# A change to a kernel

A Trainium2 kernel in Tile. Each change is traced through the code before it is run; then its result is given, and at the end why.

## The inputs

From the reference program:

~~~python
D_MODEL = 1024
BATCH = 1
SEQ = 256
DEPTH = 1
CHUNK = 64
Q_BLOCK = 128
SB_HEADS = 8
SB_HEAD_DIM = 64
SB_WIDTH = SB_HEADS * SB_HEAD_DIM
RW_HEADS = 8
RW_HEAD_DIM = 64
RW_WIDTH = RW_HEADS * RW_HEAD_DIM
W_LORA = 64
A_LORA = 64
G_LORA = 128
GN_EPS = RW_HEAD_DIM * 1e-5
N_BRANCH = 2
SB_COLS = 3 * SB_WIDTH
RW_COLS = 3 * RW_WIDTH + W_LORA + A_LORA + G_LORA
GATE_COLS = N_BRANCH * D_MODEL
IN_COLS = SB_COLS + RW_COLS + GATE_COLS
D_FF = ((8 * D_MODEL + 3 * 256 - 1) // (3 * 256)) * 256
RMS_EPS = 1e-6
MEM_LEN = 256
ATT_WIDTH = D_MODEL // 2
HEAD_DIM = 64
N_ATT_HEADS = ATT_WIDTH // HEAD_DIM
CONV_WIDTH = D_MODEL - ATT_WIDTH
CONV_K = 3
DILATED_PATTERNS = ((128, 1), (512, 4), (2048, 16))
N_MEM_HEADS = 4
MEM_HEAD_DIM = D_MODEL // N_MEM_HEADS
D_FF_2 = 4 * D_MODEL
NORM_EPS = 1e-6
NEG_INF = -1e30
IN_COLS_2 = 3 * ATT_WIDTH + 3 * CONV_WIDTH
_drawn_inputs = setup_inputs
def setup_inputs(seed=0):
    out = dict(first_inputs(seed))
    for name, value in second_inputs(seed + 1).items():
        if name != "x":
            out[name + "_2"] = value
    return out
def setup_inputs(seed=0):
    import zlib
    import numpy as np
    out = dict(_drawn_inputs(seed))
    spreads = {}
    factors = {'lnx_b': 4.558,
     'g_mix_2': 6.088,
     'g_attn_out_2': 8.0,
     'g_conv_out_2': 8.0,
     'g_xattn_2': 8.0,
     'g_mem_2': 8.0,
     'g_mlp_2': 7.439,
     'g_final_2': 2.725}
    for name, (base, spread) in spreads.items():
        noise = np.random.default_rng([zlib.crc32(name.encode()), seed]).standard_normal(out[name].shape)
        drawn = base * np.exp(spread * noise) if base else spread * noise
        out[name] = __import__('jax').numpy.asarray(drawn.astype(out[name].dtype))
    for name, factor in factors.items():
        out[name] = (out[name] * factor).astype(out[name].dtype)
    return out
~~~

## The kernel

This version passes the check below. Parts that the changes do not touch are left out, as marked.

~~~python
import math
from contextlib import ExitStack
import concourse.bass as bass
import concourse.tile as tile
from concourse import mybir
from concourse._compat import with_exitstack
F32 = mybir.dt.float32
F32R = mybir.dt.float32r
BF16 = mybir.dt.bfloat16
AF = mybir.ActivationFunctionType
ALU = mybir.AluOpType
AX = mybir.AxisListType
PSUM = bass.MemoryType.PSUM
DRAM = bass.MemoryType.DRAM
P = 128
T = 256
D = 1024
KC = D // P
KS = 4
FFN_FIRST = [("w_ffn_gate", 0), ("w_ffn_up", 0), ("w_ffn_gate", 1), ("w_ffn_up", 1)]
SW = KS * 256
AHEAD = 3
HD = 64
NH = 8
NP = NH // 2
CH = 64
FF = 2816
NEG = -1e30
EPS = 1e-6
PHASE = 192
GN_EPS = HD * 1e-5
VECS = [
# ... lines 33 to 37 left out
VOFF = {}
# ... lines 39 to 42 left out
NVEC = _o
CONSTS = [
# ... lines 45 to 48 left out
COFF = {}
# ... lines 50 to 53 left out
NCST = _o
NRES = COFF["eyeT"][0]
WEIGHTS = {
# ... lines 57 to 61 left out
}
def slabs(rows, cols, width=256):
    out, off, per = [], 0, SW // width
    for c in range(0, cols, width):
        for k in range(0, rows // P, per):
            m = min(per, rows // P - k)
            out.append((off, k, m, c))
            off += P * m * width
    return out
def width(name):
    return 256 if len(WEIGHTS[name]) < 3 else WEIGHTS[name][2]
def blocks(name):
    return -(-(WEIGHTS[name][0] // P) // (SW // width(name)))
class Net:
    def __init__(self, ctx, tc, io):
# ... lines 77 to 82 left out
        pool = lambda name, bufs=1, **k: ctx.enter_context(tc.tile_pool(name=name, bufs=bufs, **k))
        self.keep = pool("keep")
        self.cst = self.keep.tile([P, NRES], F32, name="cst")
        self.vec = self.keep.tile([P, NVEC], F32, name="vec")
        self.small = self.keep.tile([P, 8], F32, name="small")
        self.ones = self.keep.tile([P, P], F32, name="ones")
        self.pr = pool("wraw", 3)
        self.ph = pool("whi", 4)
        self.pl = pool("wlo", 4)
        acts = pool("acts")
        self.shift(acts, PHASE)
        self.xh = acts.tile([P, KC, T], F32R, name="xh")
        self.xl = acts.tile([P, KC, T], F32R, name="xl")
        self.zh = acts.tile([P, NP, T], F32R, name="zh")
        self.zl = acts.tile([P, NP, T], F32R, name="zl")
    def shift(self, pool, bytes_):
        t = pool.tile([P, bytes_ // 4], F32, name="shift")
        self.nc.gpsimd.memset(t[:, 0:1], 0.0)
    def psum(self, ctx, **bufs):
        for k, b in bufs.items():
            p = ctx.enter_context(self.tc.tile_pool(name=f"{k}{b}", bufs=b, space=PSUM, reuse_waits="tile"))
            setattr(self, "p" + k, p)
    def c(self, name):
        o, n = COFF[name]
        return self.cst[:, o:o + n]
    def load_c(self, pool, name):
        o, w = COFF[name]
        t = pool.tile([P, w], F32, name=name)
        self.nc.scalar.dma_start(t, self.io["cst"][:, o:o + w])
        return t
    def v(self, name, i):
        o = VOFF[name] + i
        return self.vec[:, o:o + 1]
    def _chain(self, ins):
        if self.last_table is not None:
            self.tc.add_manual_dep(
                ins.ins, self.last_table.name,
                mybir.DependencyInfo(mybir.DependencyClass.NoSync, mybir.DependencyReason.DATA),
                reason="table order")
        self.last_table = ins.ins
    def table(self, name):
        self._chain(self.nc.scalar.preload_act_table_set(name))
    def act(self, out, in_, func, **k):
        self._chain(self.nc.scalar.activation(out, in_, func, **k))
    def weave(self, steps):
        self.side = iter(steps)
    def unweave(self):
        for _ in self.side:
            pass
        self.side = None
    def plan(self, *items):
        for name, groups in items:
            self.queue += [(name, g * blocks(name) + b) for g in groups for b in range(blocks(name))]
    def plan_together(self, *groups, then=()):
        for b in range(blocks(groups[0][0])):
            if b == 1:
                self.plan(*then)
            self.queue += [(name, g * blocks(name) + b) for name, g in groups]
    def fetch(self, ahead):
        while self.queue and len(self.ready) < ahead:
            name, i = self.queue.pop(0)
            self.ready.append((name, i, self.slab(name, i)))
    def slab(self, name, i):
# ... lines 146 to 148 left out
        raw = self.pr.tile([P, SW], F32, tag="wraw", name="wraw")
        hi = self.ph.tile([P, SW], F32R, tag="whi", name="whi")
        lo = self.pl.tile([P, SW], F32R, tag="wlo", name="wlo")
        nc.sync.dma_start(raw[:, :w], self.io[name][off:off + P * w].rearrange("(p n) -> p n", p=P))
        nc.scalar.copy(hi[:, :w], raw[:, :w])
        nc.vector.tensor_sub(lo[:, :w], raw[:, :w], hi[:, :w].bitcast(F32))
# ... lines 155 to 157 left out
    def group(self, name, g, xh, xl, tok=False, ps=None):
        ps = self.bank() if ps is None else ps
        for b in range(blocks(name)):
            self.block(ps, name, g, b, xh, xl, tok)
        return ps
    def together(self, groups, xh, xl, between=None):
        banks = [self.bank() for _ in groups]
        for b in range(blocks(groups[0][0])):
            if b == 1 and between is not None:
                between()
            for ps, (name, g) in zip(banks, groups):
                self.block(ps, name, g, b, xh, xl, False)
        return banks
    def tokens(self, name, g, xh, xl):
        banks = [self.bank().rearrange("p c t -> p (c t)") for _ in range(2)]
        per, count = blocks(name), WEIGHTS[name][0] // P
        for b in range(per):
            hi, lo, k0, m = self.next_slab(name, g * per + b)
            for t, ps in enumerate(banks):
                tt = slice(t * P, (t + 1) * P)
                for k in range(m):
                    kk = k0 + k
# ... lines 180 to 183 left out
    def next_slab(self, name, i):
        if self.side is not None:
            next(self.side, None)
        self.fetch(AHEAD)
        which, j, slab = self.ready.pop(0)
        assert (which, j) == (name, i), (which, j, name, i)
        return slab
    def bank(self):
        return self.pmm.tile([P, 2, T], F32, tag="mm", name="mm")
    def block(self, ps, name, g, b, xh, xl, tok):
# ... lines 194 to 198 left out
        for c in range(cols):
            cc = slice(c * P, (c + 1) * P)
            for k in range(m):
                for t, (w, a) in enumerate(((hi, xh), (hi, xl), (lo, xh))):
# ... lines 203 to 210 left out
    def ax(self, name):
        return self.pax.tile([P, 512], F32, tag="ax", name=name)
    def sx(self, name):
        return self.psx.tile([P, 512], F32, tag="sx", name=name)
    def zz(self, name):
        return self.pzz.tile([P, 2, 512], F32, tag="zz", name=name)
    def mm(self, out, lhsT, rhs, start=True, stop=True):
        self.nc.tensor.matmul(out, lhsT, rhs, start=start, stop=stop, skip_group_check=True)
    def split(self, src, hi, lo):
        self.nc.scalar.copy(hi, src)
        self.nc.vector.tensor_sub(lo, src, hi.bitcast(F32))
    def rstd(self, pool, src, width, tag, turned=False):
        return self.rstd_sum(pool, [self.squares(pool, src)], width, tag, turned=turned)
    def sumsq(self, pool, s, acc):
        sq = pool.tile([P, 2, T], F32, tag="t2", name="sq", bufs=self.t2)
        self.nc.scalar.activation(sq, s, AF.Square)
        if acc is None:
            return sq
        a2 = pool.tile([P, 2, T], F32, tag="t2", name="sqa", bufs=self.t2)
        self.nc.vector.tensor_add(a2, acc, sq)
        return a2
    def turns(self, ps):
        for i in range(4):
            self.nc.tensor.transpose(ps[:, T + i % 2 * P:T + (i % 2 + 1) * P], self.c("ident"), self.c("ident"))
    def rstd_sum(self, pool, parts, width, tag, square=None, turned=False):
# ... lines 236 to 240 left out
        lg = pool.tile([P, T], F32, tag="t1", name="lg", bufs=1)
        r = pool.tile([P, T], F32, tag=tag, name=tag)
        self.act(lg, ps[:, :T], AF.Ln, bias=self.eps, scale=1.0 / width)
        self.act(r, lg, AF.Exp, scale=-0.5)
        if square is not None:
            self.act(square, lg, AF.Exp, scale=-1.0)
        return r
    def rstd_tok(self, pool, parts, width, square=None, out=None):
        pr = self.ax("rtok")
        for i, p in enumerate(parts):
            for t in range(2):
                self.mm(pr[:, t:t + 1], p[:, t * P:(t + 1) * P], self.ones[:, 0:1],
                        start=i == 0 and t == 0)
        rt = pool.tile([P, 2], F32, name="rt") if out is None else out
        self.act(rt, pr[:, 0:2], AF.Ln, bias=self.eps, scale=1.0 / width)
        if square is not None:
            self.act(square, rt, AF.Exp, scale=-1.0)
        self.act(rt, rt, AF.Exp, scale=-0.5)
        return rt
    def scaled(self, src, gname, hi, lo, first=0):
        for i, s in enumerate(src, first):
            for j in range(2):
                k, g = 2 * i + j, self.v(gname, 2 * i + j)
                self.nc.scalar.activation(hi[:, k, :], s[:, j, :], AF.Copy, scale=g)
                self.nc.vector.scalar_tensor_tensor(lo[:, k, :], s[:, j, :], g, hi[:, k, :].bitcast(F32),
                                                    op0=ALU.mult, op1=ALU.subtract)
    def squares(self, pool, src):
        acc = None
        for s in src:
            acc = self.sumsq(pool, s, acc)
        return self.folded(acc)
    def halves(self, pool, s):
        sq = self.sumsq(pool, s, None)
        return [sq[:, 0, :], sq[:, 1, :]]
    def folded(self, acc):
        self.nc.vector.tensor_add(acc[:, 0, :], acc[:, 0, :], acc[:, 1, :])
        return acc[:, 0, :]
    def normed(self, pool, src, r, gname, hi, lo):
        for i, s in enumerate(src):
            h = pool.tile([P, 2, T], F32, tag="t2", name="nh", bufs=self.t2)
            for j in range(2):
                self.nc.vector.scalar_tensor_tensor(
                    h[:, j, :], s[:, j, :], self.v(gname, 2 * i + j), r, op0=ALU.mult, op1=ALU.mult)
            self.split(h, hi[:, 2 * i:2 * i + 2, :], lo[:, 2 * i:2 * i + 2, :])
def staggered(count, *stages, apart=1):
    n = len(stages)
    for s in range(count + n - 1):
        for k, stage in zip(range(n - 1, -1, -1), stages):
            if 0 <= s - k < count:
                stage(s - k)
        for _ in range(apart):
            yield
def pair(t):
    return t.rearrange("p (o t) -> p o t", o=1).to_broadcast([P, 2, T])
def pairs(t):
    return [t[:, i:i + 2, :] for i in range(0, t.shape[1], 2)]
@with_exitstack
def network(ctx, tc, io, out):
# ... lines 299 to 326 left out
    tmp = ctx.enter_context(tc.tile_pool(name="tmp", bufs=1, reuse_waits="tile"))
    n.psum(ctx, mm=4, ax=4)
    res = ctx.enter_context(tc.tile_pool(name="res", bufs=1, reuse_waits="tile"))
    n.x = res.tile([P, KC, T], F32, name="x")
    nc.scalar.dma_start(n.x.rearrange("p c t -> p (c t)"), io["x"])
    with ExitStack() as mid:
        mem = mid.enter_context(tc.tile_pool(name="mem", bufs=1, reuse_waits="tile"))
        kT = [mem.tile([P, KC, T], F32R, name=f"kT{i}") for i in range(2)]
        vm = [mem.tile([P, 2, D], F32R, name=f"vm{i}") for i in range(2)]
        with tc.tile_pool(name="wide", bufs=1, reuse_waits="tile") as wide:
# ... lines 337 to 346 left out
def first(n):
    nc, tc = n.nc, n.tc
    with ExitStack() as ctx:
        tmp = ctx.enter_context(tc.tile_pool(name="tmp1", bufs=1))
# ... lines 351 to 353 left out
        one = ctx.enter_context(tc.tile_pool(name="one", bufs=1))
        n.shift(one, 608)
        s4 = ctx.enter_context(tc.tile_pool(name="s4", bufs=14))
        dr = ctx.enter_context(tc.tile_pool(name="dr", bufs=1, space=DRAM))
        n.shift(ctx.enter_context(tc.tile_pool(name="gap", bufs=1)), 640)
        def S(name, *shape):
            return s4.tile([P, *(shape or (NP, T))], F32, tag="s4", name=name)
        def B(name, *shape):
            return b4.tile([P, *(shape or (NP, T))], F32, tag="b4", name=name)
        xin = [S("x0"), S("x1")]
        for i in range(2):
            nc.sync.dma_start(xin[i].rearrange("p c t -> p (c t)"), n.io["x"][:, i * 1024:(i + 1) * 1024])
            n.fetch(1)
        nc.scalar.dma_start(n.vec, n.io["vec"])
# ... lines 368 to 370 left out
        xg = start.enter_context(tc.tile_pool(name="xg", bufs=1))
        gh = xg.tile([P, KC, T], F32R, name="gh")
        gl = xg.tile([P, KC, T], F32R, name="gl")
# ... lines 374 to 381 left out
        omu = one.tile([P, 14], F32, name="omu")
        o = VOFF["mu_rw"]
        nc.vector.tensor_scalar(omu, n.vec[:, o:o + 14], -1.0, 1.0, op0=ALU.mult, op1=ALU.add)
        oka = one.tile([P, NP], F32, name="oka")
        o = VOFF["k_a"]
        nc.vector.tensor_scalar(oka, n.vec[:, o:o + NP], -1.0, 1.0, op0=ALU.mult, op1=ALU.add)
        pad = [one.tile([P, 2, 272], F32, tag="pad", name=f"pad{i}", bufs=2) for i in range(2)]
# ... lines 389 to 393 left out
        def shifted(g, dst, d0, scale=None, swapped=False):
# ... lines 395 to 398 left out
            t = pad[g % 2]
            out = dst[:, d0:d0 + 2, :]
            y = tmp.tile([P, 2, T], F32, tag="c2", name="y", bufs=3) if swapped else out
            for c in range(2):
# ... lines 403 to 416 left out
        shifted(0, xs, 0, r)
        nc.sync.dma_start(n.cst, n.io["cst"][:, :NRES])
        nc.sync.dma_start(lora, n.io["lora"])
        nc.sync.dma_start(gup, n.io["g_up"])
        nc.sync.dma_start(w0b, n.io["w0"].rearrange("(o f) -> o f", o=1).to_broadcast([P, 512]))
        kf = S("k")
        shifted(1, kf, 0, r)
# ... lines 424 to 426 left out
        b4 = ctx.enter_context(tc.tile_pool(name="b4", bufs=8))
# ... lines 428 to 430 left out
        for h in range(2):
            ps = n.ax("wraw")
            n.mm(ps, xs[0:64, 0, h * P:(h + 1) * P], lora[0:64, :])
            wr = tmp.tile([P, 512], F32, tag="c2", name="wr", bufs=3)
# ... lines 435 to 454 left out
        EP = s4.tile([P, 4 * NP, CH + 1], F32, tag="rv", name="EP", bufs=3)
        nc.vector.memset(EP[:, :, 0:1], 1.0)
        EN = S("EN")
# ... lines 458 to 472 left out
        pend = one.tile([P, NP, 4], F32, name="pend")
# ... lines 474 to 477 left out
        for i in range(2):
            ps = n.ax("kss")
            ksq = tmp.tile([P, 2, T], F32, tag="c2", name="ksq", bufs=3)
            nc.scalar.activation(ksq, kk[:, 2 * i:2 * i + 2, :], AF.Square)
            n.mm(ps, n.c("blk"), ksq)
            cl = tmp.tile([P, 2, T], F32, tag="c2", name="cl", bufs=3)
# ... lines 484 to 487 left out
        AR = [S(f"AR{h}", NP, 2, P) for h in range(2)]
# ... lines 489 to 501 left out
        KB = [S(f"KB{h}", NP, 2, 2, CH) for h in range(2)]
        RX = [S(f"R{h}", NP, 2, P) for h in range(2)]
        BK = [S(f"BK{h}", NP, 2, P) for h in range(2)]
# ... lines 505 to 520 left out
        rT, vT = (s4.tile([P, NP, T], F32, tag="rv", name=k, bufs=3) for k in "rv")
# ... lines 522 to 533 left out
                                    n.c("ident"))
            nc.scalar.copy(Vt[:, h, :, :], ps.rearrange("p (j s) -> p j s", j=NP))
        bon = S("bon")
        for j in range(NP):
            nc.vector.scalar_tensor_tensor(bon[:, j, :], rT[:, j, :], n.v("r_k", j), k2[:, j, :],
                                           op0=ALU.mult, op1=ALU.mult)
        gb = S("gb")
        for i in range(2):
            ps = n.ax("bonus")
            n.mm(ps, n.c("blk"), bon[:, 2 * i:2 * i + 2, :])
            ps = ps.rearrange("p (c t) -> p c t", c=2)
            for c in range(2):
                nc.vector.tensor_mul(keep(gb[:, 2 * i:2 * i + 2, :], c), keep(ps, c),
                                     swap(vT[:, 2 * i:2 * i + 2, :], c))
        for j in range(NP):
            nc.vector.scalar_tensor_tensor(gb[:, j, :], gb[:, j, :], n.v("lnx_b", j), gT[:, j, :],
                                           op0=ALU.add, op1=ALU.mult)
            nc.scalar.activation(gT[:, j, :], gT[:, j, :], AF.Copy, scale=n.v("lnx_w", j))
        park = dr.tile([2, P, NP * T], F32, name="park")
        flat = lambda t: t.rearrange("p j c -> p (j c)")
        nc.sync.dma_start(park[0], flat(gT))
        nc.sync.dma_start(park[1], flat(gb))
        MG = [[S(f"MG{h}{q}", NP, 2, P) for q in range(2)] for h in range(2)]
        Y0 = S("Y0")
        scrM = dr.tile([2, NH, 4, 32, 32], F32, name="scrM")
        both = lambda c: n.c(c).rearrange("p (o x) -> p o x", o=1).to_broadcast([P, 2, 2 * P])
        for h in range(2):
            for q in range(2):
                pn = [n.ax("mgnh") for _ in range(2)]
                for i in range(2):
                    for c in range(2):
                        cc = slice(64 * c, 64 * c + 64)
                        for r_ in range(2):
                            rr = slice(64 * r_, 64 * r_ + 64)
                            o = pn[r_][:, i * T:(i + 1) * T].rearrange("p (a s) -> p a s", a=2)[:, :, cc]
                            n.mm(o, KB[h][rr, 2 * q + i, c].rearrange("p k s -> p (k s)"),
                                 AR[h][rr, 2 * q + i, :, cc], start=i == 0 and c == 0)
                nh = []
                for r_ in range(2):
                    ps = pn[r_].rearrange("p (i x) -> p i x", i=2)
                    nc.vector.tensor_mul(MG[h][q][:, r_:NP:2].rearrange("p i a s -> p i (a s)"), ps,
                                         both("wmask"))
                    nh.append(tmp.tile([P, 2, 2, P], F32, tag="c2", name="nhm", bufs=3))
                    nc.vector.tensor_mul(nh[r_].rearrange("p i a s -> p i (a s)"), ps, both("kmask"))
                for b in range(4):
                    bb = slice(32 * b, 32 * b + 32)
                    nc.sync.dma_start(scrM[h, 4 * q:4 * q + 4, b].rearrange("u i t -> i u t"),
                                      MG[h][q][bb, :, 0, bb])
                psn = [n.sx("nv") for _ in range(2)]
                halves = [(i, r_, slice(64 * r_, 64 * r_ + 64)) for i in range(2) for r_ in range(2)]
                for i, r_, rr in halves:
                    n.mm(psn[i][:, rr], nh[r_][:, i, 0, :], Vt[:, h, 2 * q + i, rr], start=r_ == 0)
                for i, r_, rr in halves:
                    n.mm(psn[i][rr, P:2 * P], Vt[:, h, 2 * q + i, rr], nh[r_][:, i, 1, :], start=False)
                for i in range(2):
                    j = 2 * q + i
                    nc.scalar.copy(RX[h][:, j, 1, :], psn[i][:, 0:P])
                    nc.scalar.copy(Y0[:, j, h * P:(h + 1) * P], psn[i][:, P:2 * P])
        qs, ks, vs_ = B("qs"), B("ks"), B("vs", 2, 512)
        for g in range(2):
            ps = n.group("w_sb", g, n.xh, n.xl)
            nc.scalar.activation(qs[:, 2 * g:2 * g + 2, :], ps, AF.Copy, scale=HD ** -0.5)
        for g in range(2):
            ps = n.group("w_sb", 2 + g, n.xh, n.xl)
            nc.scalar.copy(ks[:, 2 * g:2 * g + 2, :], ps)
        def sb_v(g):
            ps = n.group("w_sb", 4 + g, n.xh, n.xl, tok=True)
            nc.vector.tensor_copy(vs_[:, :, g * 256:(g + 1) * 256], ps)
        Q = s4.tile([P, 2, 528], F32, tag="rv", name="Q", bufs=3)
        qf = Q.rearrange("p g x -> p (g x)")
        for e in range(2):
            nc.sync.dma_start(qf[64 * e:64 * e + 64, :1024], scrM.rearrange("h u b i t -> (h u b) (i t)"))
        nc.vector.memset(qf[:, 0:1024:33], 1.0)
        diag = Q[:, :, :512].rearrange("p g (i t) -> p g i t", t=32)
        TF = one.tile([P, 2, 272], F32, tag="pad", name="TF", bufs=2)
        aux = one.tile([P, 2, 272], F32, tag="pad", name="aux", bufs=2)
        tf = TF.rearrange("p g x -> p (g x)")
        nc.gpsimd.memset(tf, 0.0)
        for e in range(2):
            for g in range(2):
                o = 272 * g + 8 * e
                nc.gpsimd.memset(tf[64 * e:64 * e + 64, o:o + 33 * 7 + 1:33], 1.0)
        tri = TF[:, :, :256].rearrange("p g (r t) -> p g r t", t=32)
        for t in range(1, 16):
            pr = tmp.tile([P, 2, 8, 16], F32, tag="c2", name="pr", bufs=3)
            q = diag[:, :, 0:t + 1, t:t + 1].rearrange("p g i o -> p g o i").to_broadcast([P, 2, 8, t + 1])
            nc.vector.tensor_mul(pr[:, :, :, :t + 1], tri[:, :, :, :t + 1], q)
            nc.vector.tensor_reduce(tri[:, :, :, t:t + 1], pr[:, :, :, :t + 1], axis=AX.X, op=ALU.add)
        scrX = dr.tile([64, 2, 128], F32, name="scrX")
        own, wq = (aux[:, g, :128].rearrange("p (r t) -> p r t", t=16) for g in range(2))
        nc.scalar.copy(own, tri[:, 1, :, :16])
        low16 = S("low16", 16, 16)
        for e in range(2):
            nc.sync.dma_start(scrX[:, e, :], own[64 * e:64 * e + 64].rearrange("p r t -> p (r t)"))
        for e in range(2):
            nc.sync.dma_start(low16[64 * e:64 * e + 64].rearrange("p i t -> p (i t)"),
                              scrX.rearrange("x e y -> x (e y)"))
        full = tf[:, :512].rearrange("p (g r t) -> p g r t", g=2, t=32)
        square = qf[:, :512].rearrange("p (i t) -> p i t", t=32)[:, :, 16:]
        def rows(dst, left, right):
            for r in (0, 4):
                pr = S("prw", 4, 16, 16)
                nc.vector.tensor_mul(
                    pr, left[:, r:r + 4, :].rearrange("p r (o i) -> p r o i", o=1).to_broadcast([P, 4, 16, 16]),
                    right.rearrange("p (o i) t -> p o t i", o=1).to_broadcast([P, 4, 16, 16]))
                nc.vector.tensor_reduce(dst[:, r:r + 4, :].rearrange("p r (t o) -> p r t o", o=1), pr,
                                        axis=AX.X, op=ALU.add)
        rows(wq, full[:, 0, :, :16], square)
        rows(full[:, 0, :, 16:], wq, low16)
        scrT = dr.tile([2, NH, 4, 32, 32], F32, name="scrT")
        sT = scrT.rearrange("h u b (g e r) t -> e (h u b) g (r t)", g=2, e=2)
        for e in range(2):
            nc.sync.dma_start(sT[e], tf[64 * e:64 * e + 64, :512].rearrange("p (g x) -> p g x", g=2))
        TT = [S(f"TT{h}", NH, P) for h in range(2)]
        low = n.c("low32").rearrange("p (o c) -> p o c", o=1).to_broadcast([P, NP, P])
        for h in range(2):
            nc.gpsimd.memset(TT[h], 0.0)
            for b in range(4):
                bb = slice(32 * b, 32 * b + 32)
                nc.sync.dma_start(TT[h][bb, :, bb], scrT[h, :, b, :, :].rearrange("u i t -> i u t"))
            for q in range(2):
                nc.vector.tensor_mul(MG[h][q][:, :, 0, :], MG[h][q][:, :, 0, :], low)
        sbf = tmp.tile([P, 384], F32, tag="t30", name="sbf", bufs=4)
        o, w = COFF["sbmask"]
        nc.scalar.dma_start(sbf, n.io["cst"][:, o:o + w])
        sbm = one.tile([P, 384], BF16, name="sbm")
        nc.scalar.copy(sbm, sbf)
        idb = one.tile([P, P], BF16, name="idb")
        nc.scalar.copy(idb, n.c("ident"))
        sh = b4.tile([P, NP, T], F32R, tag="b4", name="sh")
        sl = b4.tile([P, NP, T], F32R, tag="b4", name="sl")
        pz, zm = {}, {}
        half = [slice(64 * r_, 64 * r_ + 64) for r_ in range(2)]
        def sb_scores(j):
            p = pz[j] = n.zz("pz")
            for o, kc, qc in ((slice(0, T), slice(0, P), slice(0, T)), (slice(T, T + P), slice(P, T), slice(P, T))):
                for r_, rr in enumerate(half):
                    n.mm(p[:, r_, o], ks[rr, j, kc], qs[rr, j, qc], start=kc.start == 0)
            for r_ in range(2):
                n.mm(p[:, r_, :384], idb, sbm, start=False)
            z = tmp.tile([P, 2, 384], F32, tag="t30", name="zm", bufs=4)
            ab = tmp.tile([P, 2, 384], F32, tag="t30", name="ab", bufs=4)
            nc.scalar.activation(ab, p[:, :, :384], AF.Abs)
            n.act(ab, ab, AF.Exp, scale=-1.0)
            n.act(ab, ab, AF.Ln, bias=n.one)
            nc.vector.scalar_tensor_tensor(z, p[:, :, :384], 0.0, ab, op0=ALU.max, op1=ALU.add)
            zm[j] = z, ab
        def sb_weights(j):
            p, (z, ab) = pz[j], zm[j]
            for r_ in range(2):
                n.mm(p[:, r_, :384], n.c("suffix"), z[:, r_, :], start=False)
            for r_ in range(2):
                n.mm(p[:, r_, P:T], n.c("negones"), z[:, r_, T:384], start=False)
            n.act(ab, p[:, :, :384], AF.Exp)
        def sb_values(j):
            wt = zm[j][1]
            po = n.sx("po")
            for t, o, wc in ((0, slice(0, T), slice(0, T)), (1, slice(P, T), slice(T, 384))):
                for r_, rr in enumerate(half):
                    i = 2 * j + r_
                    n.mm(po[rr, o], vs_[:, t, 64 * i:64 * i + 64], wt[:, r_, wc], start=t == 0)
            of = tmp.tile([P, T], F32, tag="c2", name="of", bufs=3)
            nc.vector.tensor_copy(of, po[:, :T])
            n.split(of, sh[:, j, :], sl[:, j, :])
        early.close()
        n.psum(sb, zz=2, sx=2)
        n.weave(staggered(NP, sb_values, sb_weights, sb_scores, apart=2))
        sb_v(0)
        sb_v(1)
        gr = [B(f"gate{i}") for i in range(4)]
        def gate(g, final):
            i, h = g // 2, 2 * (g % 2)
            ps = n.group("w_gate", g, n.xh, n.xl)
            if final:
                sig(g, ps)
            else:
                nc.scalar.copy(gr[i][:, h:h + 2, :], ps)
        def sig(g, src=None):
            i, h = g // 2, 2 * (g % 2)
            for c in range(2):
                o = gr[i][:, h + c, :]
                n.act(o, o if src is None else src[:, c, :], AF.Sigmoid, bias=n.v("b_gate", 2 * g + c))
        for g in range(4):
            gate(g, False)
        n.unweave()
        sb.close()
        n.psum(late, ax=6)
        n.table("sigmoid_and_others")
        for g in range(4):
            sig(g)
        SA = [s4.tile([P, 2, NP, P], F32, tag="rv", name=f"SA{i}", bufs=3) for i in range(3)]
        Sd = [SA[i][:, 0] for i in range(3)]
        Ac = [SA[i][:, 1] for i in range(2)]
        for i in range(3):
            nc.gpsimd.memset(SA[i][:, :2 if i < 2 else 1], 0.0)
        def solve(h):
            X, px, xs, ys = RX[h], {}, {}, {}
            for q in range(2):
                px[q] = n.ax("px")
                for i in range(4):
                    u = 4 * q + i
                    n.mm(px[q][:, i * P:(i + 1) * P].rearrange("p (a s) -> p a s", a=2),
                         TT[h][:, u, :], X[:, u // 2, :, 64 * (u % 2):64 * (u % 2) + 64],
                         start=i == 0)
                xs[q] = tmp.tile([P, 4, P], F32, tag="c2", name="x0", bufs=3)
                (nc.vector.tensor_copy if q else nc.scalar.copy)(
                    xs[q].rearrange("p i s -> p (i s)"), px[q])
            yield
            for q in range(2):
                py = n.ax("py")
                for i in range(4):
                    n.mm(py[:, i * P:(i + 1) * P], MG[h][q][:, i, 0, :], xs[q][:, i, :], start=i == 0)
                ys[q] = tmp.tile([P, 4, P], F32, tag="t30", name="y1", bufs=4)
                (nc.vector.tensor_copy if q else nc.scalar.copy)(
                    ys[q].rearrange("p i s -> p (i s)"), py)
            yield
            for q in range(2):
                for i in range(4):
                    n.mm(px[q][:, i * P:(i + 1) * P], TT[h][:, 4 * q + i, :], ys[q][:, i, :], start=False)
                src = px[q].rearrange("p (j r a s) -> p j r a s", j=2, r=2, a=2)
                for i in range(2):
                    for r_ in range(2):
                        (nc.scalar.copy if r_ else nc.vector.tensor_copy)(
                            X[:, 2 * q + i, :, 64 * r_:64 * r_ + 64], src[:, i, r_])
            yield
            pg = n.ax("pg")
            py = n.ax("pgu")
            for j in range(NP):
                for a, ps in enumerate((pg, py)):
                    for r_, rr in enumerate(half):
                        n.mm(ps[rr, j * P:(j + 1) * P], X[:, j, a, rr],
                             MG[h][j // 2][:, 2 * (j % 2) + r_, 1, :], start=j == 0)
            hh = slice(h * P, (h + 1) * P)
            nc.vector.tensor_sub(AR[h][:, :, 1, :], AR[h][:, :, 1, :],
                                 pg.rearrange("p (j s) -> p j s", j=NP))
            nc.vector.tensor_add(Y0[:, :, hh], py.rearrange("p (j s) -> p j s", j=NP), Y0[:, :, hh])
        e64 = n.c("eye64").rearrange("p (o s) -> p o s", o=1).to_broadcast([P, NP, CH])
        def state(c, prev):
            h, cc = c // 2, slice(CH * (c % 2), CH * (c % 2) + CH)
            oc = slice(CH - CH * (c % 2), P - CH * (c % 2))
            X = RX[h]
            pb, pk = n.ax("pb"), n.ax("pk")
            if prev is not None:
                pa = n.ax("pa")
            for j in range(NP):
                jj = slice(j * P, (j + 1) * P)
                n.mm(pk[:, jj], BK[h][oc, j, 1, :], Vt[oc, h, j, :], start=j == 0)
                n.mm(pb[:, jj], BK[h][cc, j, 0, :], X[cc, j, 1, :], start=j == 0)
                if prev is not None:
                    n.mm(pa[:, jj], X[cc, j, 0, :], BK[h][cc, j, 0, :], start=j == 0)
            if prev is not None:
                for r_, rr in enumerate(half):
                    nc.vector.tensor_sub(
                        Ac[c - 1][rr, :, rr], e64[rr],
                        pa[rr, :].rearrange("p (j s) -> p j s", j=NP)[:, :, rr])
                for j in range(NP):
                    n.mm(pb[:, j * P:(j + 1) * P], Ac[c - 1][:, j, :], prev[:, j, :], start=False)
            for r_, rr in enumerate(half):
                part = lambda p: p[rr, :].rearrange("p (j s) -> p j s", j=NP)[:, :, rr]
                nc.scalar.copy(Sd[c][rr, :, rr], part(pk))
                nc.vector.tensor_add(Sd[c][rr, :, rr], Sd[c][rr, :, rr], part(pb))
                nc.vector.tensor_mul(Sd[c][rr, :, rr], Sd[c][rr, :, rr],
                                     pend[rr, :, c:c + 1].to_broadcast([64, NP, CH]))
        def outputs(h):
            cs = [c for c in (2 * h, 2 * h + 1) if c > 0]
            ps = n.ax("ys")
            w = len(cs) * CH
            tt = slice(cs[0] * CH, (h + 1) * P)
            for j in range(NP):
                for i, c in enumerate(cs):
                    n.mm(ps[:, j * w + i * CH:j * w + (i + 1) * CH], Sd[c - 1][:, j, :],
                         AR[h][:, j, 1, (c % 2) * CH:(c % 2 + 1) * CH], start=j == 0 and i == 0)
            nc.vector.tensor_add(Y0[:, :, tt], ps[:, :NP * w].rearrange("p (j s) -> p j s", j=NP),
                                 Y0[:, :, tt])
        def recurrence():
            s0, s1 = solve(0), solve(1)
            next(s0)
            yield
            next(s0)
            yield
            next(s0)
            next(s1)
            yield
            next(s0, None)
# ... lines 818 to 834 left out
        def normalized():
            n.table("natural_log_exp_and_others")
            yc, gw, gb = S("yc"), S("gw"), S("gb")
            nc.sync.dma_start(flat(gw), park[0])
            nc.sync.dma_start(flat(gb), park[1])
            oh, ol = norm["o"] = [s4.tile([P, NP, T], F32R, tag="s4", name=k) for k in ("oh", "ol")]
            pv = {}
            for i in range(2):
                ii = slice(2 * i, 2 * i + 2)
                ps = n.ax("mean")
                n.mm(ps, n.c("blk"), Y0[:, ii, :])
# ... lines 846 to 848 left out
                sq = tmp.tile([P, 2, T], F32, tag="c2", name="ysq", bufs=3)
# ... lines 850 to 852 left out
            for i in range(2):
                ii = slice(2 * i, 2 * i + 2)
                yi = yc[:, ii, :]
                ps = n.ax("var")
                n.mm(ps, n.c("blk"), pv[i])
                lv = tmp.tile([P, 2, T], F32, tag="t30", name="lgv", bufs=4)
# ... lines 859 to 862 left out
                nc.vector.tensor_add(yi, yi, gb[:, ii, :])
                n.split(yi, oh[:, ii, :], ol[:, ii, :])
            yield
        n.weave(recurrence())
        for g in range(4, 8):
            gate(g, True)
        for g in range(4):
            ps = n.group("w_sb_out", g, sh, sl)
            o = gr[g // 2][:, 2 * (g % 2):2 * (g % 2) + 2, :]
            nc.vector.tensor_mul(o, ps, o)
# ... lines 873 to 876 left out
        for g in range(4):
            ps = n.group("w_rw_out", g, oh, ol)
            gg = slice(2 * (g % 2), 2 * (g % 2) + 2)
            t = tmp.tile([P, 2, T], F32, tag="t2", name="mt", bufs=n.t2)
            nc.vector.tensor_mul(t, ps, gr[2 + g // 2][:, gg, :])
            nc.vector.tensor_add(t, t, gr[g // 2][:, gg, :])
            hi, lo = (n.zh, n.zl) if g < 2 else (n.xh, n.xl)
            n.split(t, hi[:, 2 * g:2 * g + 2, :], lo[:, 2 * g:2 * g + 2, :])
def branch_add(n, tmp, pool, w, hi, lo, gname, filler, after, side=False):
    nc = n.nc
    f = pool.tile([P, KC, T], F32, tag="f", name="f")
# ... lines 888 to 898 left out
    filler()
    for i, (a, b) in enumerate(zip(pairs(f), pairs(n.x))):
        nc.vector.tensor_mul(a, a, r)
        nc.vector.tensor_add(b, b, a)
        n.scaled([b], after, n.xh, n.xl, i)
def plain_add(n, w, hi, lo, between=None):
    for g, ps in enumerate(n.together([(w, g) for g in range(4)], hi, lo, between)):
        n.nc.vector.tensor_add(n.x[:, 2 * g:2 * g + 2, :], ps, n.x[:, 2 * g:2 * g + 2, :])
def ffn(n, tmp, wide, filler):
    nc, tc = n.nc, n.tc
    with tc.tile_pool(name="ffn", bufs=1, reuse_waits="tile") as pool:
# ... lines 910 to 914 left out
        fh = pool.tile([P, FF // P, T], F32R, name="fh")
        fl = pool.tile([P, FF // P, T], F32R, name="fl")
        for g in range(FF // 256):
            pg = banks[2 * g] if g < 2 else n.group("w_ffn_gate", g, n.xh, n.xl)
            s = tmp.tile([P, 2, T], F32, tag="t2", name="s", bufs=n.t2)
# ... lines 920 to 922 left out
            m = tmp.tile([P, 2, T], F32, tag="t2", name="m", bufs=n.t2)
            nc.vector.tensor_mul(m, pu, r)
            nc.vector.tensor_mul(m, m, s)
            n.split(m, fh[:, 2 * g:2 * g + 2, :], fl[:, 2 * g:2 * g + 2, :])
        n.table("natural_log_exp_and_others")
        branch_add(n, tmp, wide, "w_ffn_down", fh, fl, "norm_ffn_post", filler, "g_mix_2")
def memory(n, mem, wide, tmp, kT, vm):
    nc = n.nc
    m = wide.tile([P, KC, T], F32, tag="f", name="mraw")
    nc.scalar.dma_start(m.rearrange("p c t -> p (c t)"), n.io["mem"])
    mh = mem.tile([P, KC, T], F32R, name="memh")
    ml = mem.tile([P, KC, T], F32R, name="meml")
# ... lines 935 to 938 left out
    def kv(g, ps=None):
        ps = n.group("w_kv_mem_2", g, mh, ml, tok=g >= 4, ps=ps)
        if g < 4:
            k = tmp.tile([P, 2, T], F32, tag="t2", name="k", bufs=n.t2)
            nc.vector.tensor_mul(k, ps, r)
            n.split(k, kT[0][:, 2 * g:2 * g + 2, :], kT[1][:, 2 * g:2 * g + 2, :])
        else:
            cc = slice((g - 4) * 256, (g - 3) * 256)
            for t in range(2):
                nc.scalar.activation(vm[0][:, t, cc], ps[:, t, :], AF.Copy, scale=rt[:, t:t + 1])
                nc.vector.scalar_tensor_tensor(vm[1][:, t, cc], ps[:, t, :], rt[:, t:t + 1],
                                               vm[0][:, t, cc].bitcast(F32), op0=ALU.mult, op1=ALU.subtract)
    return kv
def hybrid(n, tmp, kv):
    nc, tc = n.nc, n.tc
    with ExitStack() as ctx:
        pool = ctx.enter_context(tc.tile_pool(name="hyb", bufs=1, reuse_waits="tile"))
        yh = pool.tile([P, KC, T], F32R, name="yh")
        yl = pool.tile([P, KC, T], F32R, name="yl")
        r2 = pool.tile([P, T], F32, name="r2")
        rs = []
        def norms():
            acc = n.squares(tmp, pairs(n.x))
            rs.append(pair(n.rstd_sum(pool, [acc], D, "rm", r2)))
            rs.append(n.rstd_tok(pool, [acc], D))
        banks = n.together([("w_in_2", g) for g in range(4)], n.xh, n.xl, norms)
        r, rt = rs
        q = pool.tile([P, NP, T], F32, name="q2")
        k = pool.tile([P, NP, T], F32, name="k2")
        v = pool.tile([P, 2, 512], F32, name="v2")
# ... lines 969 to 973 left out
        at = pool.tile([P, NP, T], F32, name="at")
        dil = n.load_c(pool, "dil").rearrange("p (h s) -> p h s", h=2)
        ws, wts = {}, {}
        half = [slice(64 * r_, 64 * r_ + 64) for r_ in range(2)]
        def scores(j):
            pz = [n.ax("pz") for _ in range(2)]
            for o, qc, kc in ((slice(0, P), slice(0, P), slice(0, P)), (slice(P, P + T), slice(P, T), slice(0, T))):
                for r_, rr in enumerate(half):
                    n.mm(pz[r_][:, o], q[rr, j, qc], k[rr, j, kc], start=o.start == 0)
            w = ws[j] = pool.tile([P, 2, 384], F32, tag="t30", name="w", bufs=3)
            st = pool.tile([P, 2, 8], F32, tag="st2", name="st2", bufs=2)
            parts = [(r_, h, slice(P * h, P + T * h)) for r_ in range(2) for h in range(2)]
            for r_, h, cols in parts:
                wc, sc = w[:, r_, cols], st[:, r_, :]
# ... lines 988 to 994 left out
        def turned(j):
            wt = wts[j] = pool.tile([P, 2, 384], F32, tag="t30", name="wt2", bufs=3)
            for r_ in range(2):
                pt = n.ax("pt")
                for b in range(3):
                    nc.tensor.transpose(pt[:, b * P:(b + 1) * P], ws[j][:, r_, b * P:(b + 1) * P], n.c("ident"))
                nc.scalar.copy(wt[:, r_, :], pt[:, :384])
        def values(j):
            wt = wts[j]
            po = n.bank().rearrange("p c t -> p (c t)")
            for t, o, wc in ((0, slice(0, T), slice(0, T)), (1, slice(P, T), slice(T, 384))):
                for r_, rr in enumerate(half):
                    i = 2 * j + r_
                    n.mm(po[rr, o], v[:, t, 64 * i:64 * i + 64], wt[:, r_, wc], start=t == 0)
            nc.vector.tensor_copy(at[:, j, :], po[:, :T])
        def dilated():
            yield from staggered(NP, values, turned, scores, apart=2)
            ra = n.rstd(tmp, pairs(at), 512, "ra", turned=True)
            n.normed(tmp, pairs(at), ra, "g_attn_out_2", yh, yl)
            yield
# ... lines 1015 to 1020 left out
        bg = pool.tile([P, NP, T], F32, name="bg")
        cg = pool.tile([P, NP, T], F32, name="cg")
        u = pool.tile([P, NP, T + 2], F32, name="u")
        cv = pool.tile([P, NP, T], F32, name="cv")
# ... lines 1025 to 1031 left out
        for g in range(2):
            gg = slice(2 * g, 2 * g + 2)
            ps = n.group("w_in_2", 10 + g, n.xh, n.xl)
            nc.vector.tensor_mul(u[:, gg, 2:], ps, cg[:, gg, :])
# ... lines 1036 to 1043 left out
        def conv_norm():
            rc = n.rstd(tmp, pairs(cv), 512, "rs", turned=True)
            kv(4, n.ax("kv").rearrange("p (c t) -> p c t", c=2))
            n.normed(tmp, pairs(cv), rc, "g_conv_out_2", yh[:, NP:, :], yl[:, NP:, :])
        plain_add(n, "w_out_2", yh, yl, conv_norm)
def cross(n, tmp, kT, vm, kv):
    nc, tc = n.nc, n.tc
    with ExitStack() as ctx:
        pool = ctx.enter_context(tc.tile_pool(name="xat", bufs=1, reuse_waits="tile"))
        oh = pool.tile([P, KC, T], F32R, name="xoh")
        ol = pool.tile([P, KC, T], F32R, name="xol")
# ... lines 1055 to 1059 left out
        rn = pool.tile([P, 2], F32, name="rn")
        nc.vector.tensor_scalar(rn, rt, -1.0, None, op0=ALU.mult)
        qh, ql, ws, wts = {}, {}, {}, {}
        for h in range(4):
            qh[h] = pool.tile([P, 2, T], F32R, tag="qh", name="qh", bufs=4)
            ql[h] = pool.tile([P, 2, T], F32R, tag="ql", name="ql", bufs=4)
# ... lines 1066 to 1068 left out
        def three(o, terms):
            m = [(a, b) for ah, al, bh, bl in terms for a, b in ((ah, bh), (ah, bl), (al, bh))]
            return [(o, a, b) for a, b in m]
        def scores(h):
            pz = n.ax("pz")
            for t in range(2):
                tt = slice(t * P, (t + 1) * P)
                for i, (o, a, b) in enumerate(three(pz[:, t * T:(t + 1) * T], [
                        (qh[h][:, c, tt], ql[h][:, c, tt], kT[0][:, 2 * h + c, :], kT[1][:, 2 * h + c, :])
                        for c in range(2)])):
                    n.mm(o, a, b, start=t == 0 and i == 0)
            st = pool.tile([P, 8], F32, tag="st", name="st", bufs=4)
            w = ws[h] = tmp.tile([P, 2, T], F32, tag="t2", name="w", bufs=n.t2)
# ... lines 1082 to 1092 left out
        def turned(h):
            pt = n.ax("pt")
            for s in range(2):
                for t in range(2):
                    nc.tensor.transpose(pt[:, s * T + t * P:s * T + (t + 1) * P],
                                        ws[h][:, t, s * P:(s + 1) * P], n.c("ident"))
            wts[h] = [pool.tile([P, 2, T], F32R, tag=f"xw{i}", name=f"xw{i}", bufs=2) for i in range(2)]
            pt = pt.rearrange("p (s t) -> p s t", s=2)
            nc.scalar.copy(wts[h][0], pt)
            nc.vector.tensor_sub(wts[h][1], pt, wts[h][0].bitcast(F32))
        def values(h):
            po = n.ax("po")
            for c in range(2):
                cc = slice(h * 256 + c * P, h * 256 + (c + 1) * P)
                for i, (o, a, b) in enumerate(three(po[:, c * T:(c + 1) * T], [
                        (vm[0][:, s, cc], vm[1][:, s, cc], wts[h][0][:, s, :], wts[h][1][:, s, :])
                        for s in range(2)])):
                    n.mm(o, a, b, start=c == 0 and i == 0)
            po = po.rearrange("p (c t) -> p c t", c=2)
            hh = slice(2 * h, 2 * h + 2)
            nc.scalar.copy(oh[:, hh, :], po)
            nc.vector.tensor_sub(ol[:, hh, :], po, oh[:, hh, :].bitcast(F32))
        def attention():
            for steps in ([(scores, 0)], [(turned, 0), (scores, 1)], [(values, 0), (turned, 1), (scores, 2)],
                          [(values, 1), (turned, 2), (scores, 3)], [], [(values, 2), (turned, 3)], [],
                          [(values, 3)]):
                for f, h in steps:
                    f(h)
                yield
# ... lines 1122 to 1126 left out
def mlp(n, tmp, out):
    nc, tc = n.nc, n.tc
    with ExitStack() as ctx:
        pool = ctx.enter_context(tc.tile_pool(name="mlp", bufs=1, reuse_waits="tile"))
        n.shift(pool, 512)
        ah = pool.tile([P, 32, T], F32R, name="ah")
        al = pool.tile([P, 32, T], F32R, name="al")
        n.scaled(pairs(n.x), "g_mlp_2", n.xh, n.xl)
        gf = pool.tile([P, D], F32, name="gf")
        r2 = pool.tile([P, 2], F32, name="r2")
        xt = pool.tile([P, 2, D], F32, name="xt")
        def norm():
            n.rstd_tok(pool, [n.squares(tmp, pairs(n.x))], D, square=r2)
        def turned():
            for f in range(2):
                pt = n.ax("turn")
                for i in range(4):
                    nc.tensor.transpose(pt[:, i * P:(i + 1) * P],
                                        n.v("g_final_2", 4 * f + i).to_broadcast([P, P]), n.c("ident"))
                nc.scalar.copy(gf[:, f * 512:(f + 1) * 512], pt)
                yield
# ... lines 1148 to 1157 left out
        for g in range(16):
            ps = banks[g] if g < 4 else n.group("w_up_2", g, n.xh, n.xl)
            a = tmp.tile([P, 2, T], F32, tag="t2", name="a", bufs=n.t2)
            nc.scalar.activation(a, ps, AF.Relu)
            m = tmp.tile([P, 2, T], F32, tag="t2", name="m", bufs=n.t2)
            nc.vector.scalar_tensor_tensor(m, ps, 0.0, a, op0=ALU.max, op1=ALU.mult)
            n.split(m, ah[:, 2 * g:2 * g + 2, :], al[:, 2 * g:2 * g + 2, :])
        n.unweave()
        o = pool.tile([P, 2, D], F32, name="o")
        st = pool.tile([P, 2, 4], F32, name="fst")
        for g in range(2):
            gg = slice(g * 512, (g + 1) * 512)
            for t, ps in enumerate(n.tokens("w_down_2", g, ah, al)):
                y = xt[:, t, gg]
                nc.vector.scalar_tensor_tensor(y, ps, r2[:, t:t + 1], y, op0=ALU.mult, op1=ALU.add)
                sq = tmp.tile([P, 512], F32, tag="t2", name="sq", bufs=n.t2)
                nc.scalar.activation(sq, y, AF.Square, accum_out=st[:, t, g:g + 1])
                nc.vector.tensor_mul(o[:, t, gg], y, gf[:, gg])
        for t in range(2):
# ... lines 1177 to 1180 left out
            for f in range(2):
# ... lines 1182 to 1184 left out
                else:
                    nc.scalar.activation(oo, oo, AF.Copy, scale=s[:, 3:4])
                nc.sync.dma_start(out[t * P:(t + 1) * P, f * 512:(f + 1) * 512], oo)
def constants():
    import numpy as np
# ... lines 1190 to 1193 left out
    same = i[:, None] // 64 == i[None, :] // 64
# ... lines 1195 to 1199 left out
    c["suffix"] = np.where(i[:, None] >= i[None, :], f(-1), f(0))
    c["negones"] = np.full((P, P), -1, f)
    tri = np.where(i[:, None] < i[None, :], f(0), f(NEG))
    c["sbmask"] = np.concatenate([tri, np.zeros((P, P), f), tri], 1)
# ... lines 1204 to 1209 left out
    c["eye64"] = np.tile(np.eye(64, dtype=f), (2, 1))
# ... lines 1211 to 1216 left out
def arrays_of(inputs):
# ... lines 1218 to 1223 left out
    mu = g["mu_rw"].reshape(-1)
    lo = slice(1536, 1792)
    order = lambda t: np.concatenate([t[..., lo], t[..., 512:1024], t[..., 0:512], t[..., 1024:1536]], -1)
    vecs = dict(g)
# ... lines 1228 to 1243 left out
        for _, k0, r, c0 in slabs(*WEIGHTS[k]):
# ... lines 1245 to 1248 left out
def kernel(**inputs):
# ... lines 1250 to 1254 left out
    for name, a in arrays_of(inputs).items():
        arrays[f"in_{name}"] = a
        io[name] = nc.dram_tensor(f"in_{name}", a.shape, mybir.dt.from_np(a.dtype), kind="ExternalInput").ap()
    out = nc.dram_tensor("out_0", (T, D), F32, kind="ExternalOutput").ap()
# ... lines 1259 to 1263 left out
~~~

## The check

Each version is built for the chip and then run in the instruction-level simulator with its race detector on. The run must end, and the outputs must be finite and agree with the reference within bounds. A version can fail by a data race, a semaphore race, a deadlock, NaN or inf, wrong values, a read of memory that it has not written, or a refusal by the build. The simulator fills memory that was never written with NaN and refuses most reads of bytes that still belong to an earlier tile. Tile gives a tile its slot at its first write; tiles of one tag take their slots in the order in which the code first writes them, while other ready work may be reordered; a deadlock over slots is found when the kernel is built.

## Change 1, to the kernel above

~~~diff
--- before.py
+++ after.py
@@ -631,12 +631,14 @@
         full = tf[:, :512].rearrange("p (g r t) -> p g r t", g=2, t=32)
         square = qf[:, :512].rearrange("p (i t) -> p i t", t=32)[:, :, 16:]
         def rows(dst, left, right):
-            for r in (0, 4):
-                pr = S("prw", 4, 16, 16)
+            for r in range(0, 8, 2):
+                if r % 4 == 0:
+                    both = S("prw", 4, 16, 16)
+                pr = both[:, r % 4:r % 4 + 2]
                 nc.vector.tensor_mul(
-                    pr, left[:, r:r + 4, :].rearrange("p r (o i) -> p r o i", o=1).to_broadcast([P, 4, 16, 16]),
-                    right.rearrange("p (o i) t -> p o t i", o=1).to_broadcast([P, 4, 16, 16]))
-                nc.vector.tensor_reduce(dst[:, r:r + 4, :].rearrange("p r (t o) -> p r t o", o=1), pr,
+                    pr, left[:, r:r + 2, :].rearrange("p r (o i) -> p r o i", o=1).to_broadcast([P, 2, 16, 16]),
+                    right.rearrange("p (o i) t -> p o t i", o=1).to_broadcast([P, 2, 16, 16]))
+                nc.vector.tensor_reduce(dst[:, r:r + 2, :].rearrange("p r (t o) -> p r t o", o=1), pr,
                                         axis=AX.X, op=ALU.add)
         rows(wq, full[:, 0, :, :16], square)
         rows(full[:, 0, :, 16:], wq, low16)
@@ -692,9 +694,7 @@
                 for r_, rr in enumerate(half):
                     i = 2 * j + r_
                     n.mm(po[rr, o], vs_[:, t, 64 * i:64 * i + 64], wt[:, r_, wc], start=t == 0)
-            of = tmp.tile([P, T], F32, tag="c2", name="of", bufs=3)
-            nc.vector.tensor_copy(of, po[:, :T])
-            n.split(of, sh[:, j, :], sl[:, j, :])
+            n.split(po[:, :T], sh[:, j, :], sl[:, j, :])
         early.close()
         n.psum(sb, zz=2, sx=2)
         n.weave(staggered(NP, sb_values, sb_weights, sb_scores, apart=2))
~~~

### Trace

1. The diff, hunk by hunk.
 - Hunk 1, `rows`: the loop goes from two trips of four rows to four trips of two. `S("prw", 4, 16, 16)` is taken only when `r % 4 == 0`, under a new name `both`. `pr` becomes the view `both[:, r % 4:r % 4 + 2]`. The multiply and the reduce use `r:r + 2`. It touches pool s4 tag "s4", tile aux (`wq`), tile TF (`full`), Q (`square`) and `low16`.
 - Hunk 2, `sb_values`: tile `of` (tag "c2", bufs=3) and its vector copy are removed. `n.split` now reads `po[:, :T]`, a PSUM tile of pool sx (tag "sx", 2 slots), and writes `sh[:, j, :]` and `sl[:, j, :]`.

2. The name `both` in hunk 1. `first` already has `both = lambda c: n.c(c)...`, used in `both("wmask")` and `both("kmask")`. Does the new assignment replace that lambda? The assignment stands inside `def rows`, so it is local to `rows`. The lambda's printed uses are in the earlier h/q loop, outside `rows`. The local is bound at r=0, since 0 % 4 == 0, before `pr = both[...]` reads it. At r=2 it is still the tile from r=0, at r=4 it is bound again, and at r=6 that second tile is kept.

3. The trips of `rows(wq, full[:, 0, :, :16], square)`.
 - r=0: tile A is `[P, 4, 16, 16]`, 1024 floats, 4096 bytes, the size of NP*T = 4*256. `pr` = A[:, 0:2], shape [P,2,16,16]. `left[:, 0:2, :]` rearranged gives [P,2,1,16], broadcast to [P,2,16,16]. `right` is [P,16,16], viewed as [P,1,16,16] and broadcast to the same shape. The reduce over the last axis gives [P,2,16,1], which matches `dst[:, 0:2, :]` rearranged to `p r t o`.
 - r=2: `pr` = A[:, 2:4], with left rows 2:4 and dst rows 2:4.
 - r=4: tile B, `pr` = B[:, 0:2], rows 4:6.
 - r=6: `pr` = B[:, 2:4], rows 6:8.
 All eight rows of dst are written, each from the same products and the same sum over i as before. Each access pattern keeps the same dimension count, with the row count 2 in place of 4.

4. Is any half of `both` read unwritten? Each reduce reads exactly the `pr` that the multiply just before it wrote. Bytes A[:, 2:4] are unwritten while r=0 runs, but the reduce at r=0 reads only A[:, 0:2]. No later reader takes the whole tile.

5. Does the finer split disturb the second call, `rows(full[:, 0, :, 16:], wq, low16)`? It reads `wq` row by row, after all of `wq` was written by the first call. Its output is columns 16:32 of group 0 of `full`. The first call read columns 0:16, and `square` lies in Q, a different tile. At r=0 it needs `wq[:, 0:2]`, written at r=0 of the first call, and at r=6 `wq[:, 6:8]`, written at r=6. `wq` is `aux[:, 1, :128]` and `own` is `aux[:, 0, :128]`, disjoint columns.

6. The neighbours on VectorE. The Trainium skill warns that an unsynchronised read of what the preceding Vector instruction wrote can be stale, so each multiply/reduce pair needs a wait. The accesses go through tile views, and Tile generates the semaphores from tracked reads and writes. The multiply at r=2 writes bytes disjoint from the reduce at r=0, so even an overlap of the two would harm nothing. The two SBUF inputs of each multiply start at partition 0, so the quadrant hang does not arise.

7. Slots of tag "s4" (14). Each call still makes two `prw` tiles, first written at r=0 and r=4, in the same place in the order as the old ones. Each is released after its second reduce; nothing between its first write and that reduce asks for another s4 tile. The number of live tiles is unchanged, so a slot deadlock gets no new edge.

8. Operands of hunk 2. `split` does `self.nc.scalar.copy(hi, src)` with src in PSUM, fp32, and output SBUF F32R. ScalarE may read PSUM. Then comes `tensor_sub(lo, src, hi.bitcast(F32))`: one PSUM input and one SBUF input. The skill's PSUM notes say that a VectorE instruction with two PSUM tensor inputs reads the second as zeros; here only one is from PSUM. Shapes are [P,256] on all sides. `cross` has the same pair in `values`: `nc.scalar.copy(oh[:, hh, :], po)` followed by the subtraction. The result is the same number, since `of` was a plain fp32 copy of `po`.

9. Do ScalarE and VectorE read the same bank at once? The skill says that two engines on one bank and quadrant collide, reads included. The subtraction reads `hi`, which the copy writes, so it must wait for the copy to complete. The two reads of `po` are therefore serial for every j from 0 to 3. Formerly the vector copy of `po` was its only reader.

10. When may `po` be overwritten? Pool sx has two slots, so j=2 takes the slot of j=0 and j=3 that of j=1. The release depends on all accessors, hence on the copy and on the subtraction. The matmuls of j=2 wait for the subtraction of j=0, which waits for the ScalarE copy of j=0, which waits only for the matmuls of j=0 and for the slot of `sh`. No step there waits for j=2, so there is no cycle. After `sb.close()` the banks go to `ax=6`; their first writers wait for the same release.

11. Is all of `po[:, :T]` written? For t=0 both halves `rr` write columns 0:256 with start true. For t=1, columns 128:256 are accumulated. Rows 0:64 and 64:128 cover all partitions, so both readers find data.

12. The removal of `of`. Its waits were on the "c2" ring and on its own readers; nothing else read it. Four c2 tiles fewer shift later ones (`x0`, `ysq`) to other slots of the same ring, still in written order. `sh` is still first written before `sl`, at j=0, so the order of tag "b4" is unchanged. The `copy` in `split` was unchained before and remains so; Copy is in every table set, so no load is added.

13. Weighing. The riskiest new access is the pair of PSUM reads of `po` by ScalarE and VectorE. It is closed by `self.nc.vector.tensor_sub(lo, src, hi.bitcast(F32))`, which needs the copy's output. The split of `rows` is arithmetic over the same rows with the same tiles, and the shadowed `both` is local. The left-out lines do not decide either hunk. The forecast is that this version passes.

Verdict before the run: it passes the check (chance of passing: 95 in 100).

### Result

The version passed the check.

## Why change 1 passed

A near version deadlocked:

~~~text
DeadlockException: Deadlock detected!
Tile TT1_1326 (needed by I-1330, InstMemset from kernel.py::647) is waiting for a slot of tag 's4' of pool 's4' (bufs=14); all of that tag's slots are held by AR0_486, AR1_487, BK0_504, BK1_505, MG00_860, MG01_861, MG10_862, MG11_863, R0_502, R1_503, TT0_1325, Vt_822, Y0_864, low16_1311.
Tile whi_2580 (needed by I-2583, InstTensorCopy from kernel.py::153) is waiting for a slot of tag 'whi' (without tag= or offset=, a tile's tag is its name) of pool 'whi' (bufs=4); all of that tag's slots are held by whi_2437, whi_2469, whi_2508, whi_2544.
[cut]
~~~

From that version to this one (the hunks that bear on the fault; one other is left out):

~~~diff
--- before.py
+++ after.py
@@ -631,29 +631,29 @@
         full = tf[:, :512].rearrange("p (g r t) -> p g r t", g=2, t=32)
         square = qf[:, :512].rearrange("p (i t) -> p i t", t=32)[:, :, 16:]
-        def rows(dst, left, right, prods):
-            for r, pr in zip((0, 4), prods):
+        def rows(dst, left, right):
+            for r in range(0, 8, 2):
+                if r % 4 == 0:
+                    both = S("prw", 4, 16, 16)
+                pr = both[:, r % 4:r % 4 + 2]
                 nc.vector.tensor_mul(
-                    pr, left[:, r:r + 4, :].rearrange("p r (o i) -> p r o i", o=1).to_broadcast([P, 4, 16, 16]),
-                    right.rearrange("p (o i) t -> p o t i", o=1).to_broadcast([P, 4, 16, 16]))
-                nc.vector.tensor_reduce(dst[:, r:r + 4, :].rearrange("p r (t o) -> p r t o", o=1), pr,
+                    pr, left[:, r:r + 2, :].rearrange("p r (o i) -> p r o i", o=1).to_broadcast([P, 2, 16, 16]),
+                    right.rearrange("p (o i) t -> p o t i", o=1).to_broadcast([P, 2, 16, 16]))
+                nc.vector.tensor_reduce(dst[:, r:r + 2, :].rearrange("p r (t o) -> p r t o", o=1), pr,
                                         axis=AX.X, op=ALU.add)
-        prods = [S("prw", 4, 16, 16) for _ in range(4)]
-        rows(wq, full[:, 0, :, :16], square, prods[:2])
+        rows(wq, full[:, 0, :, :16], square)
+        rows(full[:, 0, :, 16:], wq, low16)
         scrT = dr.tile([2, NH, 4, 32, 32], F32, name="scrT")
         sT = scrT.rearrange("h u b (g e r) t -> e (h u b) g (r t)", g=2, e=2)
+        for e in range(2):
+            nc.sync.dma_start(sT[e], tf[64 * e:64 * e + 64, :512].rearrange("p (g x) -> p g x", g=2))
         TT = [S(f"TT{h}", NH, P) for h in range(2)]
         low = n.c("low32").rearrange("p (o c) -> p o c", o=1).to_broadcast([P, NP, P])
         for h in range(2):
             nc.gpsimd.memset(TT[h], 0.0)
+            for b in range(4):
+                bb = slice(32 * b, 32 * b + 32)
+                nc.sync.dma_start(TT[h][bb, :, bb], scrT[h, :, b, :, :].rearrange("u i t -> i u t"))
             for q in range(2):
                 nc.vector.tensor_mul(MG[h][q][:, :, 0, :], MG[h][q][:, :, 0, :], low)
-        def inverted():
-            rows(full[:, 0, :, 16:], wq, low16, prods[2:])
-            for e in range(2):
-                nc.sync.dma_start(sT[e], tf[64 * e:64 * e + 64, :512].rearrange("p (g x) -> p g x", g=2))
-            for h in range(2):
-                for b in range(4):
-                    bb = slice(32 * b, 32 * b + 32)
-                    nc.sync.dma_start(TT[h][bb, :, bb], scrT[h, :, b, :, :].rearrange("u i t -> i u t"))
         sbf = tmp.tile([P, 384], F32, tag="t30", name="sbf", bufs=4)
         o, w = COFF["sbmask"]
@@ -718,6 +716,4 @@
         for g in range(4):
             gate(g, False)
-            if g == 1:
-                inverted()
         n.unweave()
         sb.close()
~~~

The tightest place is tag "s4" with bufs=14. The near run lists what is live at the `TT` memsets: AR0, AR1, BK0, BK1, four MG, R0, R1, Vt and Y0, which makes 12, plus `low16` and TT0. That is 14, so TT1 found no slot.

In the near version the last reader of `low16`, the second `rows` call, sits in `inverted()`, called after gate 1. Its `prods[2:]` tiles also get their slots only there, at their first write, after TT1 in code order. TT1 waited for `low16`, whose release needed writes into tiles queued behind TT1. The waiting `whi` is likely a consequence.

In the passing version `rows(full[:, 0, :, 16:], wq, low16)` stands before `nc.gpsimd.memset(TT[h], 0.0)`. `low16` is free by then, and 12 + 2 fits 14.

Inside `rows`, 12 + `low16` leaves one slot for `prw`. With `if r % 4 == 0`, the tile of r=0 is last read by the reduce of r=2, before the tile of r=4 is written, so one slot is enough.

The slot rule comes from the statement of the check; the holders come from the message. The direct PSUM `split` is ordered by the subtraction's read of `hi`.

The trace in hindsight. The forecast was right. Step 7 decided the slot question: two `prw` tiles per call, each released after its second reduce with no other s4 request between. It argued from an unchanged number of live tiles and did not form the total. That total is 13 held with one slot left for `prw`, then 14 of 14 at TT1. Steps 8 to 10 rightly closed the direct reads of `po`: one PSUM input per Vector instruction, the subtraction after the copy, and no cycle in sx. The pass settles, for the build and the simulator, the slot order and the values; a chip run of either version is not run.

To carry over. When work that last reads a tile is moved, or its scratch tiles are regrouped, count the slots of the shared tag at each first write, and check that the last reader of every held tile, with its own scratch slot, comes before the tile that needs that slot.
